# A change to a kernel

A Trainium2 kernel in raw Bass for eight cores. Each change is traced through the code before it is run; then its result is given, and at the end why.

## The inputs

From the reference program:

~~~python
D_MODEL = 1024
BATCH = 8
SEQ = 2048
DEPTH = 1
DEC_BATCH = 128
DEC_SEQ = 8
PAST_LEN = 16384
PAGE_SIZE = 128
CHUNK = 128
SGU_GROUPS = 4
SGU_WIDTH = D_MODEL // 2
SGU_GROUP_DIM = SGU_WIDTH // SGU_GROUPS
POOL_WINDOWS = (2, 4, 8, 16)
POOL_GROUPS = len(POOL_WINDOWS)
POOL_WIDTH = D_MODEL // 4
POOL_GROUP_DIM = POOL_WIDTH // POOL_GROUPS
POOL_STATE = max(POOL_WINDOWS) - 1
N_MEM = 256
X_HEADS = 4
X_WIDTH = D_MODEL // 4
X_HEAD_DIM = X_WIDTH // X_HEADS
N_BRANCH = 3
D_FF = 4 * D_MODEL
D_IN = 2 * SGU_WIDTH + POOL_WIDTH + X_WIDTH + N_BRANCH * D_MODEL
EPS = 1e-6
kernel_name = "hybrid_gmlp_pool_memxattn_decode_step"
def setup_inputs(seed: int = 0) -> dict:
    key = jax.random.key(seed)
    ks = iter(jax.random.split(key, 32))
    nrm = lambda shape, scale=1.0: jax.random.normal(next(ks), shape, jnp.float32) * scale
    gain = lambda shape: 1.0 + 0.05 * jax.random.normal(next(ks), shape, jnp.float32)
    L = DEPTH
    return {
        "x_prompt": nrm((BATCH, SEQ, D_MODEL)),
        "x_sample": nrm((DEC_BATCH, DEC_SEQ, D_MODEL)),
        "mem_prompt": nrm((BATCH, N_MEM, D_MODEL)),
        "cache_mem_k": nrm((L, DEC_BATCH, N_MEM, X_HEADS, X_HEAD_DIM)),
        "cache_mem_v": nrm((L, DEC_BATCH, N_MEM, X_HEADS, X_HEAD_DIM)),
        "state_pool": nrm((L, DEC_BATCH, POOL_STATE, POOL_WIDTH)),
        "g_mix": gain((L, D_MODEL)),
        "w_in": nrm((L, D_MODEL, D_IN), D_MODEL ** -0.5),
        "g_v": gain((L, SGU_WIDTH)),
        "b_v": nrm((L, SGU_WIDTH), 0.02),
        "w_s": nrm((L, SGU_GROUPS, CHUNK, CHUNK), CHUNK ** -0.5),
        "b_s": gain((L, SGU_GROUPS, CHUNK)),
        "w_pool": nrm((L, POOL_GROUPS, POOL_GROUP_DIM, POOL_GROUP_DIM), POOL_GROUP_DIM ** -0.5),
        "pool_scale": 1.0 + 0.1 * nrm((L, POOL_WIDTH)),
        "g_mem": gain((L, D_MODEL)),
        "w_kv": nrm((L, D_MODEL, 2 * X_WIDTH), D_MODEL ** -0.5),
        "w_out_a": nrm((L, SGU_WIDTH, D_MODEL), SGU_WIDTH ** -0.5),
        "w_out_b": nrm((L, POOL_WIDTH, D_MODEL), POOL_WIDTH ** -0.5),
        "w_out_c": nrm((L, X_WIDTH, D_MODEL), X_WIDTH ** -0.5),
        "w_o": nrm((L, D_MODEL, D_MODEL), D_MODEL ** -0.5),
        "g_ffn": gain((L, D_MODEL)),
        "w_up": nrm((L, D_MODEL, D_FF), D_MODEL ** -0.5),
        "w_down": nrm((L, D_FF, D_MODEL), D_FF ** -0.5),
        "g_final": gain((D_MODEL,)),
    }
~~~

## The kernel

This version passes the check below. Parts that the changes do not touch are left out, as marked.

~~~python
import contextlib
import numpy as np
import ml_dtypes
import concourse.bass as bass
import concourse.mybir as mybir
from concourse.bass_utils import run_bass_kernel_spmd
F32 = mybir.dt.float32
BF16 = mybir.dt.bfloat16
AF = mybir.ActivationFunctionType
ALU = mybir.AluOpType
EPS = 1e-6
NT = 17
TOK = 2176
SPLITS = [(0, 436), (436, 872), (872, 1308), (1308, 1744), (1744, 2176)]
C_MASK, C_GV, C_PS, C_END = 0, 128, 132, 134
B_ID, B_CUR, B_PREV, B_FST, B_SC, B_SS, B_END = 0, 128, 640, 704, 832, 1344, 2368
class Marks:
# ... lines 18 to 20 left out
    def sem(self, kind):
        if kind not in self.sems:
            self.sems[kind] = self.stack.enter_context(self.nc.semaphore(kind))
        return self.sems[kind]
    def up(self, instruction, kind, *key, by=1):
        self.level[kind] = self.level.get(kind, 0) + by
        self.steps[(kind,) + key] = self.level[kind]
        instruction.then_inc(self.sem(kind), by)
    def dma(self, instruction, kind, *key):
        self.up(instruction, kind, *key, by=16)
    def at(self, kind, *key):
        return self.sem(kind), self.known.get((kind,) + key, 1)
def write_program(known):
# ... lines 34 to 46 left out
    wpb = din("wpb", [128, 256])
    cst = din("cst", [128, C_END])
    cb = din("cb", [128, B_END], BF16)
# ... lines 50 to 58 left out
    with stack, nc.allow_non_contiguous_dma(reason="small strided rows"), \
            nc.allow_low_precision(reason="bf16 matmul operands, fp32 accumulate"):
        marks = Marks(nc, stack, known)
        up, at, dma = marks.up, marks.at, marks.dma
# ... lines 63 to 75 left out
        xst = [Xlo[:, i * 1024:(i + 1) * 1024] for i in range(4)]
        xlo16 = Xlo[:, 4096:8192].bitcast(BF16)
        xnA = [xlo16[:, i * 1024:(i + 1) * 1024] for i in range(4)]
# ... lines 79 to 90 left out
        memx = kvs[0].bitcast(F32)
        bvb = kvs[1][:, 1024:2048].bitcast(F32)
        wpf = kvs[1][:, 3072:3584].bitcast(F32)
# ... lines 94 to 100 left out
        cstt = sb("cstt", [128, C_END], F32)
        maskT = cstt[:, C_MASK:C_MASK + 128]
        gvcol = cstt[:, C_GV:C_GV + 4]
        pscol = cstt[:, C_PS:C_PS + 2]
        bnd = sb("bnd", [128, B_SC + 64], BF16)
        ones = bnd[:, B_SC:B_SC + 64]
        identb = bnd[:, B_ID:B_ID + 128]
# ... lines 108 to 110 left out
        gb = sb("gb", [128, 1024], F32)
# ... lines 112 to 126 left out
        def xrow(t):
            return x[t * 128:(t + 1) * 128, :]
        def col(i, n=1):
            return stats[:, i:i + n]
        def s_sq(i, n=1):
            return col(i, n)
        def s_rs(i, n=1):
            return col(19 + i, n)
        def s_bn(t):
            return col(38 + 6 * t, 6)
        lnv = col(140, 34).rearrange("p (t a) -> p t a", a=2)
        def s_lr(t, n=1):
            return col(174 + t, n)
        S_R2, S_SM, S_FN = 191, 208, 216
        NORMS = {t: (t, 1) for t in range(8)}
        NORMS.update({t: (t - t % 2, 2) for t in range(8, 16)})
        NORMS.update({16: (16, 1), 17: (17, 2), 18: (17, 2)})
        def hcols(j):
# ... lines 145 to 152 stand in the diff
            CH["mrg%d" % m] = 4 + m
        for n in range(2):
            CH["wo%d" % n] = 12 + n
        for g in range(4):
            for i in range(2):
                CH["up%d_%d" % (g, i)] = 14 + 4 * g + i
                CH["dn%d_%d" % (g, i)] = 16 + 4 * g + i
        slot_of = {"v": 0, "pq": 1, "u": 2, "kv": 3, "mrg0": 3}
        seq = ["mrg%d" % m for m in range(1, 8)] + ["wo0", "wo1"]
        for g in range(4):
            seq += ["up%d_0" % g, "up%d_1" % g, "dn%d_0" % g, "dn%d_1" % g]
        for i, nm in enumerate(seq):
            slot_of[nm] = i % 4
        def w_mark(nm, half=0):
            return "w%d%s" % (slot_of[nm], "ab"[half]), nm
        def W(nm):
            return slots[slot_of[nm]][:, :].rearrange("p (k c) -> p k c", k=8)
        def mrg_gate(m, k, br):
            return slots[slot_of["mrg%d" % m]][:, (k * 3 + br) * 128:(k * 3 + br + 1) * 128]
        def mrg_out(m, k):
            return slots[slot_of["mrg%d" % m]][:, 3072 + k * 128:3200 + k * 128]
        MERGE = [(m, si) for si in range(2) for m in range(3)]
# ... lines 175 to 182 stand in the diff
            return apre[:, :, 1536:2048] if j == 1 else vh
        def probs_of(j):
            return probs2 if j >= 2 else probs
        def rd_of(j, hp):
            return ([fA[6], fE][hp][:]) if j < 2 else xst[1 + hp][:, 0:512]
        def samp_of(g):
            return xst[3 - 3 * (g % 2)]
        def samp16(g):
            return samp_of(g)[:, :].bitcast(BF16)
        def tm_of(j, g):
# ... lines 193 to 202 left out
        def tensor_program(pe):
# ... lines 204 to 231 left out
            def T(t):
                b = take(("tr", t), (HT_BY[t], t))
                pe.wait_ge(*at("xn", t))
                up(transposed(b, xnA[t % 4]), "mm_tr", t)
            def TM(i):
                b = take(("tr", 17 + i), ("hmT", i))
                pe.wait_ge(*at("xn", 17 + i))
                up(transposed(b, kvs[1][:, i * 2048:i * 2048 + 1024]), "mm_tr", 17 + i)
            def V(t, parts=(0, 1)):
                w = W("v")
                if 0 in parts:
                    b = take(("v", t), ("gv", t))
                    if t < 8:
                        pe.wait_ge(*at(HT_BY[t], t))
                    if t == 0:
                        pe.wait_ge(*at(*w_mark("v", 0)))
                if 1 in parts and t == 0:
                    pe.wait_ge(*at(*w_mark("v", 1)))
                b = place[("v", t)]
                ins = chain(b[:, :], lambda k: hT[:, k, t * 128:(t + 1) * 128], lambda k: w[:, k, :], 8, 4 * parts[0], 4 * parts[-1] + 4)
                if 1 in parts:
                    up(ins, "mm_v", t)
            def P(t, parts=(0, 1)):
                w = W("pq")
                if 0 in parts:
                    take(("p", t), ("pout", t) if t >= 15 else ("plo", t))
                    if t == 0:
                        pe.wait_ge(*at(*w_mark("pq", 0)))
                    if 8 <= t < 16:
                        pe.wait_ge(*at(HT_BY[t], t))
                if 1 in parts and t == 0:
                    pe.wait_ge(*at(*w_mark("pq", 1)))
# ... lines 264 to 267 left out
            def Q(j, parts=(0, 1)):
                w = W("pq")
                c0, c1 = hcols(j)
                if j == 4:
                    pe.wait_ge(*at(HT_BY[16], 16))
                for ft in range(2):
                    if 0 in parts:
                        take(("q", j, ft), (q_by(j), j, ft))
                    b = place[("q", j, ft)]
                    ins = chain(b[:, 0:c1 - c0], lambda k: w[:, k, 256 + ft * 128:256 + (ft + 1) * 128], lambda k: hT[:, k, c0:c1],
                                8, 4 * parts[0], 4 * parts[-1] + 4)
                    if 1 in parts:
                        up(ins, "mm_q", j, ft)
            def bc(tab, o, n, g):
                return tab[:, o + g * n:o + (g + 1) * n]
            def WIN(j):
# ... lines 284 to 290 stand in the diff
                for ft in range(2):
                    b = take(("win", j, ft), ("pm", j, ft))
                    for t in btiles(j):
                        pr = prs if t == 16 else prt[t % 5]
                        o = 0 if j == 4 else (t % 4) * 128
                        if j == 4:
                            jobs = [(o, [(pr[:, hl * 256:hl * 256 + 256], lambda g: bc(bnds, 0, 128, g)) for hl in range(2)] +
                                     [(sth[0:120, c, hl, :], lambda g, c=c: bnds[0:120, 512 + c * 512 + g * 128:640 + c * 512 + g * 128])
                                      for c in range(2) for hl in range(2)])]
                        elif t == 0:
                            f0 = lambda g: bnd[:, B_FST + g * 32:B_FST + g * 32 + 16]
                            f1 = lambda g: bnd[:, B_FST + g * 32 + 16:B_FST + g * 32 + 32]
                            jobs = [(0, [(pr[:, 0:256], f0), (pr[:, 0:256], f1), (pr[:, 256:512], f0)]),
                                    (16, [(pr[:, hl * 256:hl * 256 + 256], lambda g: bc(bnd, B_CUR, 128, g)[:, 16:128]) for hl in range(2)])]
                        else:
                            pp = prt[(t - 1) % 5]
                            jobs = [(o, [(pr[:, hl * 256:hl * 256 + 256], lambda g: bc(bnd, B_CUR, 128, g)) for hl in range(2)] +
                                     [(pp[:, hl * 256:hl * 256 + 256], lambda g: bnd[:, B_PREV + g * 16:B_PREV + g * 16 + 16]) for hl in range(2)])]
# ... lines 309 to 315 left out
            def U(j, g, parts=(0, 1)):
                w = W("u")
                c0, c1 = hcols(j)
                if 0 in parts:
                    take(("u", j, g), ("ug", j, g))
                    if j == 0 and g == 0:
                        pe.wait_ge(*at(*w_mark("u", 0)))
                if 1 in parts and j == 0 and g == 0:
                    pe.wait_ge(*at(*w_mark("u", 1)))
                b = place[("u", j, g)]
                ins = chain(b[:, 0:c1 - c0], lambda k: w[:, k, g * 128:(g + 1) * 128], lambda k: hT[:, k, c0:c1], 8, 4 * parts[0], 4 * parts[-1] + 4)
                if 1 in parts:
                    up(ins, "mm_u", j, g)
# ... lines 329 to 357 left out
            def S(j, hp):
                c0, c1 = hcols(j)
                if j == 0:
                    pe.wait_ge(*at("kT"))
                pe.wait_ge(*at(q_by(j), j, hp))
                for mc in range(2):
                    for hh in range(2):
                        b = take(("s", j, hp, mc, hh), ("pr", j, hp, mc, hh))
                        up(mm(b[:, :], kT_p[hh * 64:(hh + 1) * 64, hp, mc * 128:(mc + 1) * 128], oT[hh * 64:(hh + 1) * 64, hp, c0:c1], True, True),
                           "mm_s", j, hp, mc, hh)
# ... lines 368 to 494 left out
            T(0)
            warm(3)
            V(0, (0,))
            T(1)
            V(1, (0,))
            T(2)
            V(0, (1,))
            V(1, (1,))
            T(3)
            V(2)
            T(4)
            V(3)
            T(5)
            V(4)
            T(6)
            V(5)
            T(7)
# ... lines 512 to 522 left out
            U(0, 0)
            U(0, 1)
            MIX(0, 0)
            U(0, 2)
            MIX(0, 1)
            T(8)
            U(0, 3)
            MIX(0, 2)
            U(1, 0)
            MIX(0, 3)
            T(9)
            U(1, 1)
            MIX(1, 0)
            U(1, 2)
            MIX(1, 1)
            T(10)
            U(1, 3)
            MIX(1, 2)
            T(11)
            MIX(1, 3)
            P(8)
            P(9)
            P(10)
            P(11)
            Q(2)
            TM(0)
            V(8)
            TM(1)
            V(9)
            V(10)
            KV()
            V(11)
# ... lines 555 to 574 stand in the diff
            Q(3)
            AV(1, 0)
            AV(1, 1)
            V(12)
            V(13)
            T(16)
            V(14)
            V(15)
            Q(4)
            P(16)
            V(16)
# ... lines 586 to 588 left out
            U(3, 0)
            U(3, 1)
            MIX(3, 0)
            U(3, 2)
            MIX(3, 1)
            U(3, 3)
# ... lines 595 to 599 left out
            S(2, 0)
            B(0, 0)
            G(0, 1)
            S(2, 1)
# ... lines 604 to 613 left out
            S(3, 0)
# ... lines 615 to 617 left out
            S(3, 1)
# ... lines 619 to 661 left out
            for g in range(4):
                for si in range(5):
                    for f in range(8):
                        UPF(g, si, f)
                for t in range(NT):
                    DN(g, t)
        def scalar_program(act):
            def fn(out, in_, func, **kw):
                return act.activation(out=out, in_=in_, func=func, **kw)
            def square(t):
# ... lines 672 to 678 stand in the diff
                    act.wait_ge(*at("const", "qbd"))
                up(fn(kvs[1][:, i * 2048:i * 2048 + 1024], memx[:, i * 1024:(i + 1) * 1024], AF.Square, accum_out=s_sq(17 + i)), "sumsq", 17 + i)
            def T(t):
                b = place[("tr", t)]
                act.wait_ge(*at("mm_tr", t))
                up(fn(hT[:, :, t * 128:(t + 1) * 128], b[:, :].bitcast(BF16).rearrange("p (k c) -> p k c", k=8), AF.Identity), "hT_act", t)
            def TM(i):
                b = place[("tr", 17 + i)]
                act.wait_ge(*at("mm_tr", 17 + i))
                up(fn(hmT[:, :, i * 128:(i + 1) * 128], b[:, :].bitcast(BF16).rearrange("p (k c) -> p k c", k=8), AF.Identity), "hmT", i)
            def V(t):
                act.wait_ge(*at("mm_v", t))
                if t >= 8 and t < 16:
                    act.wait_ge(*at("vh", t - (8 if t < 12 else 4)))
                if 8 <= t < 16 and t % 4 < 2:
                    act.wait_ge(*at("apre", t // 4 - 1, 2 + t % 4))
                if t == 16:
                    act.wait_ge(*at("o", 1, 1))
                up(fn(gv_of[t][:], place[("v", t)][:, :], AF.Gelu_apprx_tanh), "gv", t)
            def P(t):
# ... lines 699 to 702 left out
                up(fn(pr[:, 0:256], place[("p", t)][:, 0:256], AF.Identity), "phi", t)
            def Q(j):
                c0, c1 = hcols(j)
                for ft in range(2):
                    act.wait_ge(*at("mm_q", j, ft))
                    up(fn(oT[:, ft, c0:c1], place[("q", j, ft)][:, 0:c1 - c0], AF.Identity), "q_act", j, ft)
            def U(j, g):
                c0, c1 = hcols(j)
                act.wait_ge(*at("mm_u", j, g))
                act.wait_ge(*at("apre", j - 1, g) if j else at("vh", 4 + g))
                if j >= 2 and g >= 2:
                    act.wait_ge(*at("o", j - 2, g - 2))
                if j == 3 and g == 3:
                    act.wait_ge(*at("vh", 16))
                up(fn(ug_of[g][:, 0:c1 - c0], place[("u", j, g)][:, 0:c1 - c0], AF.Gelu_apprx_tanh), "ug", j, g)
            def U4():
                act.wait_ge(*at("mm_u4"))
                act.wait_ge(*at("sth"))
                up(fn(fW[2][:], place[("u4",)][:, :], AF.Gelu_apprx_tanh), "ug4")
            def S(j, hp):
                pr = probs_of(j)
                for mc in range(2):
                    for hh in range(2):
                        act.wait_ge(*at("mm_s", j, hp, mc, hh))
                        if (mc, hh) == (0, 0) and j in (1, 3):
                            act.wait_ge(*at("mm_bd", j - 1, hp))
                        up(fn(pr[:, hp * 4 + hh * 2 + mc, :], place[("s", j, hp, mc, hh)][:, :], AF.Exp, scale=0.125), "pr", j, hp, mc, hh)
            def AV(j, hp):
# ... lines 731 to 740 left out
                up(fn(rd, place[("bd", j, hp)][:, :], AF.Ln), "rl", j, hp)
                act.wait_ge(*at("rl", j, hp))
                up(fn(rd, rd, AF.Exp, scale=-1.0), "rd", j, hp)
            def K_cast():
                act.wait_ge(*at("kf", 1))
                up(fn(kT_p[:].rearrange("p h m -> p (h m)"), fW[3][:], AF.Identity), "kT")
            def V_cast(t):
                act.wait_ge(*at("vf", t))
                up(fn(v_p[:, t, :], fW[t][:, 0:256], AF.Identity), "vp", t)
            def SA1(g):
# ... lines 751 to 753 left out
                up(fn(samp16(g)[:, 0:256], place[("sa1", g)][:, 0:256], AF.Exp, scale=0.125, accum_out=col(c)), "sa_e", g)
            def G(m, si):
                c0, c1 = SPLITS[si]
                for br in range(3):
# ... lines 758 to 765 left out
                    up(fn(gates[n % 11][:, 0:c1 - c0], place[("g", m, si, br)][:, 0:c1 - c0], AF.Sigmoid), "sg", m, si, br)
            def UPF(g, si, f):
# ... lines 768 to 774 left out
                    act.wait_ge(*at("hT_dma%d" % (t % 4), "f", t))
                elif n >= 11:
                    g_, s_, f_ = (n - 11) // 40, (n - 11) // 8 % 5, (n - 11) % 8
                    act.wait_ge(*at("sq_pool" if f_ % 2 else "sq_dve", g_, s_, f_))
                up(fn(rl_of(g, si, f)[:, 0:c1 - c0], place[("up", g, si, f)][:, 0:c1 - c0], AF.Relu), "relu", g, si, f)
            dma(act.dma_start(out=grow, in_=gvec[0].unsqueeze(0)), "d_grow")
            dma(act.dma_start(out=identb, in_=cb[:, B_ID:B_ID + 128]), "d_ident")
            act.wait_ge(*at("const", "onef"))
            fn(tiny[:], onef[0:1, 0:8], AF.Square)
            square(0)
# ... lines 785 to 802 stand in the diff
            V(7)
            for t in range(4):
                P(t)
            Q(0)
            square(8)
            for t in range(4, 8):
                P(t)
            Q(1)
            square(9)
            square(10)
            square(11)
            U(0, 0)
            U(0, 1)
            U(0, 2)
            T(8)
            U(0, 3)
            U(1, 0)
            T(9)
            U(1, 1)
            U(1, 2)
            T(10)
            U(1, 3)
            T(11)
# ... lines 826 to 832 left out
            square(12)
            square(13)
            V(8)
            TM(1)
            V(9)
            square(14)
            square(15)
            V(10)
            K_cast()
            V_cast(0)
# ... lines 843 to 856 stand in the diff
            P(15)
            AV(1, 0)
            AV(1, 1)
            V(12)
            V(13)
            T(16)
            V(14)
            V(15)
            P(16)
            V(16)
            U4()
            for g in range(4):
                U(3, g)
            G(0, 0)
            S(2, 0)
            G(0, 1)
            S(2, 1)
# ... lines 874 to 878 left out
            S(3, 0)
            SA1(0)
            G(2, 1)
            S(3, 1)
# ... lines 883 to 899 left out
            for t in range(NT):
# ... lines 901 to 903 left out
                up(fn(jnk, Xt(t), AF.Square, accum_out=col(S_R2 + t)), "r2", t)
# ... lines 905 to 908 left out
            for t in range(NT - 1):
                act.wait_ge(*at("dn", 3, t, 1, 0))
                act.wait_ge(*at("fin_sq", t - 1) if t else at("r2", NT - 1))
                up(fn(jnk, Xt(t), AF.Square, accum_out=col(S_FN + 3 * t)), "fin_sq", t)
            t = NT - 1
            c = S_FN + 3 * t
            for i, (n, p, a, e) in enumerate(((0, 0, 0, 512), (1, 0, 512, 768), (1, 1, 768, 1024))):
# ... lines 916 to 918 left out
                up(fn(jnk[:, a:e], Xt(t)[:, a:e], AF.Square, accum_out=col(c + i)), "fin_sq", t, i)
# ... lines 920 to 922 left out
            up(fn(yt[:, 0:512], yt[:, 0:512], AF.Identity, scale=col(c + 5)), "y_scaled")
            act.wait_ge(*at("y_scaled"))
            dma(act.dma_start(out=y[t * 128:(t + 1) * 128, 0:512], in_=yt[:, 0:512]), "d_y_half")
        def vector_program(dve):
# ... lines 927 to 932 left out
            def stt(out, in0, scalar, in1, op0, op1):
                return dve.scalar_tensor_tensor(out=out, in0=in0, scalar=scalar, in1=in1, op0=op0, op1=op1)
            def copy(out, in_):
                return dve.tensor_copy(out=out, in_=in_)
            def gain_row(n):
                dve.wait_ge(*at("mm_gain", n))
                up(copy(gb[:, n * 512:(n + 1) * 512], place[("gain", n)][:, :]), "gb_row", n)
            def mean(t, n=1):
                dve.wait_ge(*at("sumsq", t + n - 1))
                up(ts(s_sq(t, n), s_sq(t, n), 1.0 / 1024, EPS, ALU.mult, ALU.add), "meansq", t)
            def N(t):
# ... lines 944 to 950 stand in the diff
                    dve.wait_ge(*at("rstd", 17))
                up(stt(kvs[1][:, i * 2048:i * 2048 + 1024], memx[:, i * 1024:(i + 1) * 1024], s_rs(17 + i), gm, ALU.mult, ALU.mult), "xn", 17 + i)
            def T(t):
                dve.wait_ge(*at("mm_tr", t))
                up(copy(hT[:, :, t * 128:(t + 1) * 128], place[("tr", t)][:, :].bitcast(BF16).rearrange("p (k c) -> p k c", k=8)), "hT_dve", t)
            def V(t):
                dve.wait_ge(*at("gv", t))
                up(dve.bn_stats(out=s_bn(t), in_=gv_of[t][:]), "bn", t)
                dve.wait_ge(*at("bn", t))
                up(dve.bn_aggr(out=lnv[:, t, :], in_=s_bn(t)), "bn", t, "aggr")
# ... lines 961 to 963 left out
            def VO(t):
                sc = (lnv[:, t, 0:1], s_lr(t), ALU.subtract, ALU.mult)
# ... lines 966 to 970 left out
                if t >= 15:
                    up(ts(xst[3 if t == 15 else 0][:, 0:512], gv_of[t][:], *sc), "v_out", t)
            def P(t):
# ... lines 974 to 977 left out
                if t >= 15:
                    up(copy(xst[1 if t == 15 else 2][:, 0:256], b[:, 0:256]), "pout", t)
# ... lines 980 to 985 left out
                        ins = copy(oT[:, ft, c0:c1], b[:, 0:c1 - c0])
                    else:
                        for hh in range(2):
                            h = 2 * ft + hh
                            ins = copy(qbd[hh * 64:(hh + 1) * 64, ft, :, h * 8:(h + 1) * 8],
                                       b[hh * 64:(hh + 1) * 64, 0:128].rearrange("p (b l) -> p b l", l=8))
                    up(ins, "q", j, ft)
            def WIN(j):
                c0, c1 = hcols(j)
                for ft in range(2):
# ... lines 996 to 1004 stand in the diff
                dve.wait_ge(*at("d_bsb"))
                up(tt(CC[:].rearrange("p g i -> p (g i)"), place[("cc",)][:, :], bsb, ALU.add), "cc")
            def MIX(j, g):
                dve.wait_ge(*at("mm_mix", j, g))
                if j == 0 and g == 0:
                    dve.wait_ge(*at("cc"))
                if g >= 2:
                    dve.wait_ge(*at("apre", j, g - 2))
                up(stt(tm_of(j, g)[:].rearrange("p (t i) -> p t i", i=128), place[("mix", j, g)][:, :].rearrange("p (t i) -> p t i", i=128),
                       gvcol[:, g:g + 1], CC[:, g:g + 1, :].broadcast_to([128, 4, 128]), ALU.mult, ALU.add), "tm", j, g)
            def MIX4():
# ... lines 1016 to 1018 left out
                for g in range(4):
                    ins = stt(fW[3][:, g * 128:(g + 1) * 128].rearrange("p (b l) -> p b l", l=8), b[:, g * 128:(g + 1) * 128].rearrange("p (b l) -> p b l", l=8),
                              gvcol[:, g:g + 1], CC[:, g:g + 1, 0:8].broadcast_to([128, 16, 8]), ALU.mult, ALU.add)
                up(ins, "tm4")
            def KV():
                dve.wait_ge(*at("apre", 0, 3))
                for hp in range(2):
                    dve.wait_ge(*at("mm_kv", hp))
                    up(copy(fW[3][:, hp * 256:(hp + 1) * 256], place[("k", hp)][:, 0:256]), "kf", hp)
                for t in range(2):
                    dve.wait_ge(*at("mm_kv", 2 + t))
                    if t == 1:
# ... lines 1031 to 1037 stand in the diff
            def history():
                h2 = hist[0:120, :].rearrange("p (c x) -> p c x", c=2)
                dve.wait_ge(*at("d_hist", 1))
                up(copy(sth[0:120, :, 0, :], h2), "sth_hi")
                dve.wait_ge(*at("sth_hi"))
                up(tt(sth[0:120, :, 1, :], h2, sth[0:120, :, 0, :], ALU.subtract), "sth")
            def AV(j, hp):
                c0, c1 = hcols(j)
                dve.wait_ge(*at("rd", j, hp))
                up(tt(oT[:, hp, c0:c1], place[("bo", j, hp)][:, :], rd_of(j, hp), ALU.mult), "o", j, hp)
            def WPO(m):
# ... lines 1049 to 1057 left out
            def SA2b(g):
                dve.wait_ge(*at("mm_sa2b", g))
                dve.wait_ge(*at("sa_r", g))
                up(ts(samp16(g)[:, 512:768], place[("sa2b", g)][:, 0:256], col(S_SM + 2 * g + 1), None, ALU.mult), "sa_o", g)
# ... lines 1062 to 1070 left out
            def B(m, si):
                c0, c1 = SPLITS[si]
                for br in range(3):
# ... lines 1074 to 1076 left out
                    up(tt(sg[:, 0:c1 - c0], place[("b", m, si, br)][:, 0:c1 - c0], sg[:, 0:c1 - c0], ALU.mult), "mul", m, si, br)
            def WO(t):
# ... lines 1079 to 1090 left out
                up(tt(fA[t % 4][:].bitcast(BF16)[:, 512:1024], Xt(t)[:, 512:1024], gb[:, 512:1024], ALU.mult), "xg_dve", t)
            def UPF(g, si, f):
# ... lines 1093 to 1095 left out
                up(tt(CR[:, f, c0:c1], rl[:, 0:c1 - c0], rl[:, 0:c1 - c0], ALU.mult), "sq_dve", g, si, f)
            def DN(g, t, n, p=0, a=0, e=512):
                xs = Xt(t)[:, n * 512 + a:n * 512 + e]
                dve.wait_ge(*at("mm_dn", g, t, n, p))
                up(stt(xs, place[("dn", g, t, n, p)][:, 0:e - a], col(S_R2 + t), xs, ALU.mult, ALU.add), "dn", g, t, n, p)
            def F2(t):
                c = S_FN + 3 * t
                dve.wait_ge(*at("fin_sq", t))
                up(ts(col(c + 1), col(c), 1.0 / 1024, EPS, ALU.mult, ALU.add), "fin_ms", t)
            def F3(t, a=0, e=1024):
# ... lines 1106 to 1111 left out
                up(stt(yts[t % 8][:, a:e], Xt(t)[:, a:e], col(S_FN + 3 * t + 2), gb[:, a:e], ALU.mult, ALU.mult), "y_out", t, e)
            up(dve.memset(onef[:], 1.0), "const", "onef")
            up(dve.memset(nhalf[:], -0.5), "const", "nhalf")
            up(dve.memset(qbd, 0.0), "const", "qbd")
            up(dve.memset(ones, 1.0), "const", "ones")
            gain_row(0)
            mean(0)
            gain_row(1)
            N(0)
            mean(1)
            N(1)
# ... lines 1123 to 1153 stand in the diff
                P(t)
            V(7)
            mean(8, 2)
            VF(4, 4)
            WIN(1)
            for t in range(4, 8):
                VO(t)
            spatial_bias()
            N(8)
            MIX(0, 0)
            N(9)
            mean(10, 2)
            MIX(0, 1)
            N(10)
            MIX(0, 2)
            N(11)
# ... lines 1170 to 1173 left out
            mean(17, 2)
# ... lines 1175 to 1181 left out
            mean(12, 2)
            mask(1)
            V(9)
            N(12)
            mean(14, 2)
            V(10)
            KV()
            V(11)
            T(12)
            N(13)
            VF(8, 4)
# ... lines 1193 to 1205 stand in the diff
            P(13)
            P(14)
            mean(16)
            P(15)
            Q(3)
            N(16)
            AV(1, 0)
            AV(1, 1)
            history()
            V(12)
# ... lines 1216 to 1277 left out
            up(ts(r2, r2, 1.0 / 1024, EPS, ALU.mult, ALU.add), "r2_inv", 0)
# ... lines 1279 to 1308 left out
            up(ts(col(c + 4), col(c + 2), col(c + 3), 1.0 / 1024, ALU.add, ALU.mult), "fin_part", 1)
            F3(t - 1, 512, 1024)
            dve.wait_ge(*at("fin_rs", t))
            up(stt(yts[t % 8][:, 512:1024], Xt(t)[:, 512:1024], col(c + 5), gb[:, 512:1024], ALU.mult, ALU.mult), "y_last")
        def gpsimd_program(pool):
            def tt(out, in0, in1, op):
                return pool.tensor_tensor(out=out, in0=in0, in1=in1, op=op)
            def load(nm, *after):
                if after:
                    pool.wait_ge(*at(*after))
                dma(pool.dma_start(out=slots[slot_of[nm]][:, :], in_=wpk[CH[nm]]), *w_mark(nm))
# ... lines 1320 to 1328 stand in the diff
                pool.wait_ge(*at("meansq", t))
                up(tt(s_rs(t, n), s_sq(t, n), nhalf[:, 0:n], ALU.pow), "rstd", t)
            def VF(t, n):
                pool.wait_ge(*at("lnv", t))
                up(tt(s_lr(t, n), lnv[:, t:t + n, 1], nhalf[:, 0:n], ALU.pow), "lnr", t)
            def mask(i):
                pool.wait_ge(*at("wsm", i))
                up(pool.tensor_copy(out=wsT[i], in_=wsf[i]), "wsT", i)
            def MIX(j, g):
                c0, c1 = hcols(j)
                pool.wait_ge(*at("ug", j, g))
                pool.wait_ge(*at("tm", j, g))
                up(tt(apre[:, g, c0:c1], tm_of(j, g)[:], ug_of[g][:], ALU.mult), "apre", j, g)
            def MIX4():
                pool.wait_ge(*at("ug4"))
                pool.wait_ge(*at("tm4"))
                up(tt(apre[:, :, 2048:2176], fW[3][:].rearrange("p (g i) -> p g i", g=4), fW[2][:].rearrange("p (g i) -> p g i", g=4), ALU.mult), "apre4")
            def load_kv(g):
                i = g % 2
                if g == 0:
                    pool.wait_ge(*at("xn", 18))
# ... lines 1350 to 1354 left out
                dma(pool.dma_start(out=kvs[i][:, 0:2048], in_=ck[g]), "d_k%d" % i, g)
                dma(pool.dma_start(out=kvs[i][:, 2048:4096], in_=cv[g]), "d_v%d" % i, g)
            def chunk_out(t):
                g2 = xst[3 if t == 15 else 0][:, 0:512]
                pool.wait_ge(*at("v_out", t))
                up(tt(g2, g2, gb[:, 0:512], ALU.mult), "v_gain", t)
                pool.wait_ge(*at("v_gain", t))
                up(tt(g2, g2, gb[:, 512:1024], ALU.add), "v_rows", t)
# ... lines 1363 to 1371 left out
            def WO(t):
# ... lines 1373 to 1377 left out
                up(tt(fA[t % 4][:].bitcast(BF16)[:, 0:512], Xt(t)[:, 0:512], gb[:, 0:512], ALU.mult), "xg_pool", t)
            def UPF(g, si, f):
                c0, c1 = SPLITS[si]
                rl = rl_of(g, si, f)
                pool.wait_ge(*at("relu", g, si, f))
                up(tt(CR[:, f, c0:c1], rl[:, 0:c1 - c0], rl[:, 0:c1 - c0], ALU.mult), "sq_pool", g, si, f)
            def F2(t):
                c = S_FN + 3 * t
                pool.wait_ge(*at("fin_ms", t))
                up(tt(col(c + 2), col(c + 1), nhalf[:, 0:1], ALU.pow), "fin_rs", t)
# ... lines 1388 to 1410 stand in the diff
            VF(4, 4)
            load("kv")
            MIX(0, 0)
            MIX(0, 1)
            rstd(10, 2)
            MIX(0, 2)
            MIX(0, 3)
            for g in range(4):
                MIX(1, g)
            rstd(17, 2)
# ... lines 1421 to 1467 left out
            for t in range(NT - 1):
                F2(t)
            t = NT - 1
            pool.wait_ge(*at("dn", 3, t, 0, 0))
            pool.wait_ge(*at("d_gb", "final"))
            pool.wait_ge(*at("d_y%d" % (t % 8), t - 8))
            up(tt(yts[t % 8][:, 0:512], Xt(t)[:, 0:512], gb[:, 0:512], ALU.mult), "y_half")
            c = S_FN + 3 * t
            pool.wait_ge(*at("fin_part", 1))
            up(tt(col(c + 5), col(c + 4), nhalf[:, 0:1], ALU.pow), "fin_rs", t)
# ... lines 1478 to 1484 stand in the diff
            def TD(t):
                sp.wait_ge(*at("xn", t))
                dma(sp.dma_start_transpose(out=hT[:, :, t * 128:(t + 1) * 128], in_=xnA[t % 4]), "hT_dma%d" % (t % 4), t)
            def load_X(t):
                dma(sp.dma_start(out=Xt(t), in_=xrow(t)), "X_in%d" % (t % 8), t)
# ... lines 1490 to 1497 stand in the diff
            for t in range(8, 12):
                load_row(t)
            sp.wait_ge(*at("x_in3", 11))
            dma(sp.dma_start(out=gm, in_=gvec[1].partition_broadcast(128)), "d_gm")
# ... lines 1502 to 1508 stand in the diff
                dma(sp.dma_start(out=hist[0:120, c * 256:(c + 1) * 256], in_=spst[c * 8:(c + 1) * 8].rearrange("b r c -> (b r) c")), "d_hist", c)
            dma(sp.dma_start(out=pool_s[:, 0:7, :], in_=spst[:, 8:15, :]), "d_pool_old")
            for t in range(12, 16):
                load_row(t)
            sp.wait_ge(*at("kf", 1))
            dma(sp.dma_start(out=mkT, in_=fW[3][:]), "d_kv_out", 0)
            for t in range(2):
                sp.wait_ge(*at("vf", t))
                dma(sp.dma_start(out=mv[t * 128:(t + 1) * 128, :], in_=fW[t][:, 0:256]), "d_kv_out", 1 + t)
            for t in (13, 14, 15):
                TD(t)
            load_row(16)
            sp.wait_ge(*at("pout", 15))
            dma(sp.dma_start(out=pool_p, in_=xst[1][113:128, 0:256]), "d_pool_p")
            sp.wait_ge(*at("xn", 16))
            dma(sp.dma_start(out=gb[:], in_=gbv.partition_broadcast(128)), "d_gb", "v")
            sp.wait_ge(*at("pout", 16))
            dma(sp.dma_start(out=pool_s[:, 7:15, :], in_=xst[2][:, 0:256]), "d_pool_s")
            for o, t in enumerate((15, 16)):
                sp.wait_ge(*at("v_rows", t))
                dma(sp.dma_start(out=cvo[o * 128:(o + 1) * 128, :], in_=xst[3 if t == 15 else 0][:, 0:512]), "d_cvo%d" % o)
            dma(sp.dma_start(out=gb[:], in_=gvec[2].partition_broadcast(128)), "d_gb", "ffn")
# ... lines 1531 to 1539 left out
            for t in range(NT):
                sp.wait_ge(*at("xg_pool", t))
                sp.wait_ge(*at("xg_dve", t))
                dma(sp.dma_start_transpose(out=hT[:, :, t * 128:(t + 1) * 128], in_=fA[t % 4][:].bitcast(BF16)), "hT_dma%d" % (t % 4), "f", t)
            dma(sp.dma_start(out=gb[:], in_=gvec[3].partition_broadcast(128)), "d_gb", "final")
            for t in range(NT - 1):
                sp.wait_ge(*at("y_out", t, 1024))
                dma(sp.dma_start(out=y[t * 128:(t + 1) * 128, :], in_=yts[t % 8]), "d_y%d" % (t % 8), t)
            t = NT - 1
            sp.wait_ge(*at("y_last"))
            dma(sp.dma_start(out=y[t * 128:(t + 1) * 128, 512:1024], in_=yts[t % 8][:, 512:1024]), "d_y_last")
# ... lines 1551 to 1578 left out
def kernel(x_prompt, x_sample, mem_prompt, cache_mem_k, cache_mem_v, state_pool,
# ... lines 1580 to 1610 left out
    wpb = np.zeros((128, 2, 128), np.float32)
    for g in range(4):
        o = (g % 2) * 64
        wpb[o:o + 64, g // 2, o:o + 64] = wp[g].T
    cst = np.zeros((128, C_END), np.float32)
    cst[:, C_MASK:C_MASK + 128] = np.triu(np.ones((128, 128)))
    cst[:, C_GV:C_GV + 4] = A(g_v)[0].reshape(4, 128).T
    cst[:, C_PS:C_PS + 2] = A(pool_scale)[0].reshape(2, 128).T
# ... lines 1619 to 1622 left out
    for g, w_ in enumerate((2, 4, 8, 16)):
        inw = (d_ >= 0) & (d_ < w_)
        cbf[:, B_CUR + g * 128:B_CUR + (g + 1) * 128] = inw / w_ - np.eye(128)
# ... lines 1626 to 1632 left out
        cbf[:, B_SC + g * 128:B_SC + (g + 1) * 128] = (inw & same) / w_ - np.eye(128)
# ... lines 1634 to 1640 left out
    shared = {"wpk": wpk, "wst": f(wst.reshape(128, 1024)), "bsx": f(bs.reshape(512)), "wpb": f(wpb.reshape(128, 256)),
              "cst": cst, "cb": cbf, "gvec": f(gvec), "gbv": f(gbv)}
    xp, xs, mem = A(x_prompt), A(x_sample), A(mem_prompt)
    ckk, cvv, sp = A(cache_mem_k)[0], A(cache_mem_v)[0], A(state_pool)[0]
# ... lines 1645 to 1667 left out
~~~

## The check

Each version is built for the chip and then run in the instruction-level simulator with its race detector on. The run must end, and the outputs must be finite and agree with the reference within bounds. A version can fail by a data race, a semaphore race, a deadlock, NaN or inf, wrong values, a read of memory that it has not written, or a refusal by the build. The simulator fills memory that was never written with NaN and refuses most reads of bytes that still belong to an earlier tile.

## Change 1, to the kernel above

~~~diff
--- before.py
+++ after.py
@@ -145,8 +145,8 @@
             return (2048, 2176) if j == 4 else (j * 512, (j + 1) * 512)
         def btiles(j):
             return [16] if j == 4 else [4 * j + i for i in range(4)]
-        HT_BY = {t: "hT_act" for t in (0, 2, 4, 6, 8, 9, 10, 11, 16)}
-        HT_BY.update({t: "hT_dve" for t in (1, 3, 5, 7, 12)})
+        HT_BY = {t: "hT_act" for t in (0, 3, 8, 9, 10, 11, 16)}
+        HT_BY.update({t: "hT_dve" for t in (1, 2, 4, 5, 6, 7, 12)})
         HT_BY.update({t: "hT_dma%d" % (t % 4) for t in (13, 14, 15)})
         CH = {"v": 0, "pq": 1, "u": 2, "kv": 3}
         for m in range(8):
@@ -175,8 +175,10 @@
         MERGE = [(0, 0), (0, 1), (1, 0), (1, 1), (2, 0), (2, 1)] + [(m, si) for si in range(2, 5) for m in range(3)] + \
                 [(m, si) for m in range(3, 8) for si in range(5)]
         GATE_NO = {ms: 3 * i for i, ms in enumerate(MERGE)}
+        def xst_of(t):
+            return memx[:, (t - 4) * 1024:(t - 3) * 1024] if t in (4, 5) else xst[t - 6 if t in (6, 7) else t % 4]
         def x_by(t):
-            return "%s%d" % ("x_pool" if 2 <= t < 8 else "x_in", t % 4)
+            return "x_pool%d" % t if 2 <= t < 8 else "x_in%d" % (t % 4)
         def q_by(j):
             return "q_act" if j < 2 else "q"
         def vh_of(j):
@@ -284,7 +286,7 @@
                 c0, c1 = hcols(j)
                 pe.wait_ge(*at("plo", btiles(j)[-1]))
                 if j == 0:
-                    pe.wait_ge(*at("d_bnd"))
+                    pe.wait_ge(*at("d_tab", 1))
                 if j == 4:
                     pe.wait_ge(*at("sth"))
                     pe.wait_ge(*at("d_bnds"))
@@ -555,20 +557,20 @@
             T(12)
             S(0, 0)
             WIN(2)
+            U(2, 0)
             S(0, 1)
-            U(2, 0)
+            U(2, 1)
             AV(0, 0)
             AV(0, 1)
-            U(2, 1)
+            U(2, 2)
             MIX(2, 0)
-            U(2, 2)
+            U(2, 3)
             MIX(2, 1)
-            U(2, 3)
             MIX(2, 2)
             MIX(2, 3)
             P(12)
+            S(1, 0)
             P(13)
-            S(1, 0)
             P(14)
             S(1, 1)
             P(15)
@@ -672,7 +674,7 @@
                 act.wait_ge(*at(x_by(t), t))
                 if t >= 4:
                     act.wait_ge(*at("mm_tr", t - 4))
-                up(fn(xnA[t % 4], xst[t % 4], AF.Square, accum_out=s_sq(t)), "sumsq", t)
+                up(fn(xnA[t % 4], xst_of(t), AF.Square, accum_out=s_sq(t)), "sumsq", t)
             def square_mem(i):
                 if i == 0:
                     act.wait_ge(*at("d_mem", 1))
@@ -785,18 +787,16 @@
             square(1)
             T(0)
             square(2)
-            T(2)
             square(3)
             square(4)
             V(0)
             V(1)
             square(5)
-            T(4)
+            T(3)
+            square(6)
             V(2)
-            square(6)
+            square(7)
             V(3)
-            square(7)
-            T(6)
             V(4)
             V(5)
             V(6)
@@ -843,14 +843,16 @@
             V_cast(1)
             V(11)
             S(0, 0)
+            U(2, 0)
             S(0, 1)
+            U(2, 1)
             AV(0, 0)
             AV(0, 1)
-            for g in range(4):
-                U(2, g)
+            U(2, 2)
+            U(2, 3)
             P(12)
+            S(1, 0)
             P(13)
-            S(1, 0)
             P(14)
             S(1, 1)
             square(16)
@@ -944,7 +946,7 @@
                 if t == 0:
                     dve.wait_ge(*at("gb_row", 1))
                 dve.wait_ge(*at("rstd", NORMS[t][0]))
-                up(stt(xnA[t % 4], xst[t % 4], s_rs(t), gb[:], ALU.mult, ALU.mult), "xn", t)
+                up(stt(xnA[t % 4], xst_of(t), s_rs(t), gb[:], ALU.mult, ALU.mult), "xn", t)
             def NM(i):
                 if i == 0:
                     dve.wait_ge(*at("d_gm"))
@@ -996,9 +998,9 @@
                     dve.wait_ge(*at("mm_win", j, ft))
                     up(copy(pm[:, ft, c0:c1], place[("win", j, ft)][:, 0:c1 - c0]), "pm", j, ft)
             def mask(i):
-                dve.wait_ge(*at("d_wst%d" % i))
+                dve.wait_ge(*at("d_wst%d" % i, *(["wpf"] if i else [])))
                 if i == 0:
-                    dve.wait_ge(*at("d_cst"))
+                    dve.wait_ge(*at("d_tab", 1))
                 up(tt(wsf[i], wsf[i], maskT.unsqueeze(1).broadcast_to([128, 4, 128]), ALU.mult), "wsm", i)
             def spatial_bias():
                 dve.wait_ge(*at("mm_cc"))
@@ -1031,7 +1033,7 @@
                         dve.wait_ge(*at("wsT", 1))
                     up(copy(fW[t][:, 0:256], place[("vm", t)][:, 0:256]), "vf", t)
             def pool_weights():
-                dve.wait_ge(*at("d_wpf"))
+                dve.wait_ge(*at("d_wst1", "wpf"))
                 for ft in range(2):
                     ins = ts(wpbd[:, ft, :], wpf[:, ft * 128:(ft + 1) * 128], pscol[:, ft:ft + 1], None, ALU.mult)
                 up(ins, "wpbd")
@@ -1123,31 +1125,33 @@
             T(1)
             mean(2)
             N(2)
+            T(2)
             mean(3)
             N(3)
             mean(4)
-            T(3)
             N(4)
             mean(5)
             N(5)
+            T(4)
+            mean(6)
+            N(6)
             T(5)
-            mean(6)
+            mean(7)
+            N(7)
+            T(6)
             V(0)
-            N(6)
-            mean(7)
             V(1)
-            N(7)
+            T(7)
             V(2)
-            T(7)
             V(3)
-            V(4)
-            V(5)
             VF(0, 4)
             for t in range(4):
                 P(t)
             for t in range(4):
                 VO(t)
             mask(0)
+            V(4)
+            V(5)
             V(6)
             WIN(0)
             for t in range(4, 8):
@@ -1193,13 +1197,13 @@
             WIN(2)
             for t in range(8, 12):
                 VO(t)
+            N(14)
             AV(0, 0)
             AV(0, 1)
-            pool_weights()
-            N(14)
+            N(15)
             MIX(2, 0)
             MIX(2, 1)
-            N(15)
+            pool_weights()
             MIX(2, 2)
             MIX(2, 3)
             P(12)
@@ -1320,9 +1324,9 @@
             def load_half(nm, a):
                 dma(pool.dma_start(out=slots[slot_of[nm]][:, a * 2048:(a + 1) * 2048], in_=wpk[CH[nm]][:, a * 2048:(a + 1) * 2048]), *w_mark(nm, a))
             def load_row(t):
-                if t >= 4:
-                    pool.wait_ge(*at("xn", t - 4))
-                dma(pool.dma_start(out=xst[t % 4], in_=xrow(t)), x_by(t), t)
+                if t in (6, 7):
+                    pool.wait_ge(*at("xn", t - 6))
+                dma(pool.dma_start(out=xst_of(t), in_=xrow(t)), x_by(t), t)
             def rstd(t, n=1):
                 if t == 0:
                     pool.wait_ge(*at("const", "nhalf"))
@@ -1388,23 +1392,22 @@
             load_half("v", 0)
             load_row(2)
             load_half("v", 1)
-            load_row(3)
+            for t in (3, 4, 5):
+                load_row(t)
             rstd(0)
-            load_row(4)
+            load_row(6)
             rstd(1)
-            load_row(5)
+            load_row(7)
+            load_half("pq", 0)
             rstd(2)
-            load_row(6)
+            load_half("pq", 1)
             rstd(3)
             rstd(4)
-            load_row(7)
-            load_half("pq", 0)
+            load_half("u", 0)
             rstd(5)
-            load_half("pq", 1)
+            load_half("u", 1)
             rstd(6)
-            load_half("u", 0)
             rstd(7)
-            load_half("u", 1)
             VF(0, 4)
             mask(0)
             rstd(8, 2)
@@ -1478,7 +1481,7 @@
         def sync_program(sp):
             def load_row(t):
                 if t >= 4:
-                    sp.wait_ge(*at("xn", t - 4))
+                    sp.wait_ge(*at("xn", t - 2 if t in (8, 9) else t - 4))
                 dma(sp.dma_start(out=xst[t % 4], in_=xrow(t)), x_by(t), t)
             def load_wst(i):
                 dma(sp.dma_start(out=wsf[i], in_=wst[:, i * 512:(i + 1) * 512].rearrange("p (g i) -> p g i", g=4)), "d_wst%d" % i)
@@ -1490,8 +1493,8 @@
             for t in range(2):
                 load_row(t)
             sp.wait_ge(*at(*w_mark("pq", 0)))
-            dma(sp.dma_start(out=bnd[:, B_CUR:B_SC], in_=cb[:, B_CUR:B_SC]), "d_bnd")
-            dma(sp.dma_start(out=cstt[:], in_=cst), "d_cst")
+            dma(sp.dma_start(out=bnd[:, B_CUR:B_SC], in_=cb[:, B_CUR:B_SC]), "d_tab", 0)
+            dma(sp.dma_start(out=cstt[:], in_=cst), "d_tab", 1)
             load_wst(0)
             dma(sp.dma_start(out=bvb, in_=gbv[512:1024].partition_broadcast(128)), "d_bvb")
             dma(sp.dma_start(out=bsb, in_=bsx.partition_broadcast(128)), "d_bsb")
@@ -1502,7 +1505,7 @@
             for i in range(2):
                 dma(sp.dma_start(out=memx[:, i * 1024:(i + 1) * 1024], in_=mem[i * 128:(i + 1) * 128, :]), "d_mem", i)
             load_wst(1)
-            dma(sp.dma_start(out=wpf, in_=wpb), "d_wpf")
+            dma(sp.dma_start(out=wpf, in_=wpb), "d_wst1", "wpf")
             dma(sp.dma_start(out=bnds, in_=cb[:, B_SC:B_END]), "d_bnds")
             sp.wait_ge(*at("apre", 0, 2))
             for c in range(2):
~~~

### Trace

1. Hunks in order.
 - `HT_BY`: row 3 goes to ScalarE; rows 2, 4 and 6 go to VectorE.
 - `xst_of`: rows 4 and 5 are staged in `memx` (`kvs[0]`), rows 6 and 7 in `xst[0]` and `xst[1]`. `x_by` names one semaphore per row, `x_pool2` to `x_pool7`.
 - `WIN` waits on `d_tab`. `U(2,*)` and `S` are interleaved anew on TensorE and ScalarE, and P(13) and S(1,0) swap.
 - `square` and `N` read `xst_of(t)`. The ScalarE start order changes.
 - `mask` and `pool_weights` wait on shared semaphores.
 - VectorE start order changes: V(4) and V(5) move after `mask(0)`, N(14) and N(15) move up, `pool_weights` moves down.
 - GpSimd: `load_row` guard, and the order of loads and `rstd`.
 - SP: rows 8 and 9 wait on xn 6 and 7; `d_bnd`+`d_cst` become `d_tab`; `d_wpf` joins `d_wst1`.

2. Transposes against `HT_BY`. ScalarE now runs T(0), T(3), T(8) to T(11), T(16). VectorE runs T(1), T(2), T(4), T(5), T(6), T(7), T(12). These equal the two tables exactly. V(t) waits `at(HT_BY[t], t)`, so V(2) waits hT_dve 2 and V(3) waits hT_act 3. No mark lacks an increment.

3. Staging rows 4 and 5. Is `memx` free at the start, and is it released before `mem` arrives? `kvs[0]` is 4096 bf16 columns, hence 2048 fp32; row 5 takes 1024:2048 and fits. The first write is the GpSimd-issued DMA. Readers are `square(4)`, `square(5)`, then N(4), N(5), each after `x_pool4`/`x_pool5`.
 The next writer is the `d_mem` DMA, issued after `sp.wait_ge(*at("x_in3", 11))`. Row 11 is issued only after xn 7, which VectorE reaches after xn 5, and sumsq 5 precedes xn 5 through meansq and rstd. Both readers are closed off. Any other aliases of `kvs[0]` are defined in lines left out; the printed ones (`bvb`, `wpf`) are in `kvs[1]`.

4. Rows 6 and 7 and after. Row 6 goes to `xst[0]`, guarded by `pool.wait_ge(*at("xn", t - 6))`, xn 0; row 7 to `xst[1]` after xn 1. Rows 2 and 3 use slots 2 and 3, never written before. SP row 8 reuses `xst[0]` after `t - 2` = xn 6; row 9 reuses `xst[1]` after xn 7. Row 10 reuses `xst[2]`, last read by N(2), after xn 6; row 11 reuses `xst[3]` after xn 7. Row 12 needs xn 8. Each overwrite follows its last reader.

5. Does `xnA` survive the new order? `square(t)` scribbles on `xnA[t % 4]` after mm_tr t-4. For example, `square(6)` waits mm_tr 2 and `square(7)` waits mm_tr 3. N(t) follows through sumsq, meansq and rstd, so it too comes after the transpose read.

6. Shared semaphores. The Trainium skill warns that two DMAs in flight on one semaphore can meet an intermediate count early. `d_tab` reaches 16 then 32; both printed waits use key 1, which is 32, the full sum of both DMAs. Nothing printed waits for 16. `d_wst1` reaches 16 with the weights and 32 with `wpf`; `mask(1)` and `pool_weights` wait for 32. Only the complete total satisfies each, so no mixture can pass early. `gvcol` and `pscol` are read on VectorE after `mask(0)` waited for 32. The semaphore tally is even: two more `x_pool` names, two names removed.

7. Deadlock at the start, run by hand.
 - VectorE N(0), N(1) need rstd 0 and 1. GpSimd reaches rstd(0) after loads without waits; row 6 needs xn 0, row 7 needs xn 1, both possible.
 - T(1) needs mm_tr 1; TensorE needs hT_act 0, given by ScalarE after `square(1)`.
 - N(2) to N(4) need sumsq 2 to 4, all ahead of ScalarE V(0). T(2) needs TensorE past V(1)'s first half, which needs hT_dve 1, done.
 - N(5) needs `square(5)`, after V(0) and V(1); TensorE finishes those after T(2), whose xn 2 is done.
 - VectorE T(4) needs TensorE T(3) and V(2): hT_dve 2 is done.
 - N(6) needs `square(6)` after ScalarE T(3): mm_tr 3 needs xn 3, done. T(5) needs V(3), hence hT_act 3, done.
 - N(7) needs `square(7)` after ScalarE V(2), possible. T(6) needs V(4), hence hT_dve 4, done; T(7) needs V(5), hence hT_dve 5, done.

8. Bank waits. The body of `take` is left out. If banks rotate by eight, T(5) waits gv 0, T(6) gv 1, V(5) hT_dve 2 and T(7) hT_act 3; every one is issued ahead of the consumer in step 7's order. No cycle appears.

9. V(4) and V(5) on VectorE move behind P, VO(0 to 3) and `mask(0)`. Does anything before them need their result? VO(0) needs lnr from GpSimd `VF(0, 4)`, fed by V(0) to V(3) only. ScalarE V(4) to V(7) wait only on mm_v, and P's phi follows them without VectorE's bn. `mask(0)` needs SP, which waits on pq half 0, loaded before rstd(2). `VF(4, 4)` still follows V(7).

10. Middle section. TensorE: S(0,0), WIN(2), U(2,0), S(0,1), U(2,1), AV(0,0), AV(0,1), U(2,2), MIX(2,0), U(2,3). ScalarE keeps the same relative order of S, U and AV. The early U(2,0) and U(2,1) write `ug_of[0]` and `ug_of[1]`, with `act.wait_ge(*at("apre", j - 1, g) ...)`. Might these be the reciprocal buffers of AV? The `o(j - 2, g - 2)` wait exists only for g of 2 and 3, and those stay after AV in ScalarE order. VectorE AV(0,0) precedes its MIX and needs only ScalarE rd, issued before U(2,2). The definition of `ug_of` is left out, but the `vh 4+g` wait points to distinct tiles per g.
 Bank rotation by eight here: MIX(2,2) would need o(0,0), S(1,0) the tm and ug of block 2, S(1,1) the release of P(12). All come earlier on their engines.

11. VectorE moves: N(14) ahead of AV. Its rstd 14 covers 14 and 15, fed by mean(14,2) much earlier; GpSimd's position of it is left out. N(15) needs that same mark. `pool_weights` now follows MIX(2,1), which needs TensorE MIX(2,1); no printed line before that needs `wpbd`. The overwrite of `wpf` by `load_kv(1)` has its guard in left-out lines.

12. P(13) before S(1,0) agrees on TensorE and ScalarE; VectorE runs P(12), P(13), P(14) in order. Operands of `N` from `memx` start at partition 0 in fp32 beside `gb`, so the start-quadrant hazard the Trainium skill gives for two SBUF inputs does not arise.

13. Weighing. No printed line gives a failing order. The riskiest new access is the staging of rows 4 and 5 in `memx`, closed by the x_in3 wait for row 11, itself behind xn 7. What remains is unseen aliasing of `kvs[0]` and bank allocation. The forecast is that the version passes.

Verdict before the run: it passes the check (chance of passing: 86 in 100).

### Result

The version passed the check. It also gave the right result on a Trainium2 chip.

## Why change 1 passed

A near version failed with a semaphore race:

~~~text
SemaphoreRace: Activation (I-6293) waits for semaphore $192 x_pool2 >= 16, which can be met by Pool (I-9005) (incremented it to 16) and also by Pool (I-9014) (incremented it to 32): on hardware the wait may pass after either.
~~~

From that version to this one:

~~~diff
--- before.py
+++ after.py
@@ -179,5 +179,5 @@
             return memx[:, (t - 4) * 1024:(t - 3) * 1024] if t in (4, 5) else xst[t - 6 if t in (6, 7) else t % 4]
         def x_by(t):
-            return "%s%d" % ("x_pool" if 2 <= t < 8 else "x_in", t % 4)
+            return "x_pool%d" % t if 2 <= t < 8 else "x_in%d" % (t % 4)
         def q_by(j):
             return "q_act" if j < 2 else "q"
@@ -287,5 +287,5 @@
                 pe.wait_ge(*at("plo", btiles(j)[-1]))
                 if j == 0:
-                    pe.wait_ge(*at("d_bnd"))
+                    pe.wait_ge(*at("d_tab", 1))
                 if j == 4:
                     pe.wait_ge(*at("sth"))
@@ -999,7 +999,7 @@
                     up(copy(pm[:, ft, c0:c1], place[("win", j, ft)][:, 0:c1 - c0]), "pm", j, ft)
             def mask(i):
-                dve.wait_ge(*at("d_wst%d" % i))
+                dve.wait_ge(*at("d_wst%d" % i, *(["wpf"] if i else [])))
                 if i == 0:
-                    dve.wait_ge(*at("d_cst"))
+                    dve.wait_ge(*at("d_tab", 1))
                 up(tt(wsf[i], wsf[i], maskT.unsqueeze(1).broadcast_to([128, 4, 128]), ALU.mult), "wsm", i)
             def spatial_bias():
@@ -1034,5 +1034,5 @@
                     up(copy(fW[t][:, 0:256], place[("vm", t)][:, 0:256]), "vf", t)
             def pool_weights():
-                dve.wait_ge(*at("d_wpf"))
+                dve.wait_ge(*at("d_wst1", "wpf"))
                 for ft in range(2):
                     ins = ts(wpbd[:, ft, :], wpf[:, ft * 128:(ft + 1) * 128], pscol[:, ft:ft + 1], None, ALU.mult)
@@ -1494,6 +1494,6 @@
                 load_row(t)
             sp.wait_ge(*at(*w_mark("pq", 0)))
-            dma(sp.dma_start(out=bnd[:, B_CUR:B_SC], in_=cb[:, B_CUR:B_SC]), "d_bnd")
-            dma(sp.dma_start(out=cstt[:], in_=cst), "d_cst")
+            dma(sp.dma_start(out=bnd[:, B_CUR:B_SC], in_=cb[:, B_CUR:B_SC]), "d_tab", 0)
+            dma(sp.dma_start(out=cstt[:], in_=cst), "d_tab", 1)
             load_wst(0)
             dma(sp.dma_start(out=bvb, in_=gbv[512:1024].partition_broadcast(128)), "d_bvb")
@@ -1506,5 +1506,5 @@
                 dma(sp.dma_start(out=memx[:, i * 1024:(i + 1) * 1024], in_=mem[i * 128:(i + 1) * 128, :]), "d_mem", i)
             load_wst(1)
-            dma(sp.dma_start(out=wpf, in_=wpb), "d_wpf")
+            dma(sp.dma_start(out=wpf, in_=wpb), "d_wst1", "wpf")
             dma(sp.dma_start(out=bnds, in_=cb[:, B_SC:B_END]), "d_bnds")
             sp.wait_ge(*at("apre", 0, 2))
~~~

The change is easiest to break in the loads that GpSimd issues. Row 6 used to wait for xn 2 and row 7 for xn 3. Their guard is now `pool.wait_ge(*at("xn", t - 6))`, so xn 0 and xn 1. That is enough for the bytes of `xst[0]` and `xst[1]`, but xn 0 does not imply that ScalarE has passed its wait for row 2, or that row 2's load has raised its count.

The near version still named the semaphore with `t % 4`, so rows 2 and 6 shared `x_pool2` and rows 3 and 7 shared `x_pool3`. Its message has the Activation wait for 16 met by two Pool increments, to 16 and to 32; by the printed lines only `square(2)` waits there for 16, and only the loads of rows 2 and 6 raise that count. In the kernel before the change, row 6's wait on xn 2 kept them apart, since xn 2 follows sumsq 2.

`"x_pool%d" % t` gives every row from 2 to 7 its own count, as the Trainium skill's DMA page asks for each slot in flight. That adds two names, and merging `d_bnd`, `d_cst` and `d_wpf` into `d_tab` and `d_wst1` takes two away; saving names is the likely motive. The merged waits ask for 32, the sum of both DMAs, so neither alone can meet them.

The trace in hindsight. Step 12 is wrong to have P(13) before S(1,0): the new order on both TensorE and ScalarE is P(12), S(1,0), P(13). The two engines still agree, so the forecast does not suffer. Steps 3, 4 and 6 carry the forecast: staging slots are freed by xn 6, xn 7 and the row 11 wait, and the merged semaphores are waited for at 32. The gap is that step 6 tested `d_tab` and `d_wst1` but not the row semaphores; step 1 only listed `x_pool2` to `x_pool7`, and no step asked whether row 6's increment could meet row 2's wait. Step 8 guessed an eight-bank rotation, and step 10 used it again. Steps 3, 10 and 11 left aliases, `ug_of` and GpSimd's order to unprinted lines; the pass shows no fault there in the run made.

To carry over. When a DMA's guard is loosened so that it may issue earlier, check both that its destination is free and that its increment cannot meet a pending wait for an earlier DMA on the same semaphore. When two DMAs are merged onto one semaphore, check that every wait asks for their sum, or that the increment it does not count is ordered after the wait or after the increment it counts.
